# A change to a kernel

A Trainium2 kernel in raw Bass. Each change is traced through the code before it is run; then its result is given, and at the end why.

## The inputs

From the reference program:

~~~python
D_MODEL = 1024
BATCH = 1
SEQ = 512
DEPTH = 1
HEAD_DIM = 64
NSA_HEADS = 8
NSA_KV_HEADS = 2
NSA_GROUP = NSA_HEADS // NSA_KV_HEADS
CMP_BLOCK = 32
CMP_STRIDE = 16
CMP_HIDDEN = 256
SLC_BLOCK = 64
N_SELECT = 16
WINDOW = 512
NSA_Q_BLOCK = 64
N_BRANCH = 3
CONV_CHANNELS = 256
CONV_WIDTH = 31
GLA_HEADS = 4
GLA_KEY_DIM = 128
GLA_VALUE_DIM = 256
GLA_GATE_RANK = 16
GLA_TAU = 16.0
GLA_CHUNK = 64
REL_BUCKETS = 32
REL_MAX_DIST = 128
D_FF = -(-8 * D_MODEL // (3 * 256)) * 256
PLE_DIM = 256
EPS = 1e-6
NEG = -1e30
BIG = 1e30
D_MIX = NSA_HEADS * HEAD_DIM + CONV_CHANNELS + GLA_VALUE_DIM
IN_SPLITS = (
    NSA_HEADS * HEAD_DIM,
    NSA_KV_HEADS * HEAD_DIM, NSA_KV_HEADS * HEAD_DIM,
    NSA_KV_HEADS * HEAD_DIM, NSA_KV_HEADS * HEAD_DIM,
    NSA_KV_HEADS * HEAD_DIM, NSA_KV_HEADS * HEAD_DIM,
    NSA_HEADS * N_BRANCH,
    2 * CONV_CHANNELS,
    GLA_KEY_DIM, GLA_KEY_DIM, GLA_VALUE_DIM,
    GLA_GATE_RANK,
    GLA_VALUE_DIM,
)
D_IN = sum(IN_SPLITS)
def setup_inputs(seed=0):
    out = dict(first_inputs(seed))
    for name, value in second_inputs(seed + 1).items():
        if name != "x":
            out[name + "_2"] = value
    return out
def setup_inputs(seed=0):
    import zlib
    import numpy as np
    out = dict(_drawn_inputs(seed))
    spreads = {}
    factors = {'cmp_pos_k': 24.436,
     'cmp_b1_k': 64.0,
     'cmp_pos_v': 3.146,
     'cmp_b1_v': 8.0,
     'conv_b': 5.1,
     'conv_ln_g': 3.04,
     'conv_ln_b': 8.0,
     'gla_b_alpha': 8.0,
     'gla_norm_g': 3.86,
     'ple_norm_g': 6.85,
     'ctx_2': 3.646,
     'c_ctx_2': 5.158,
     'norm1_g_2': 3.135,
     'norm2_g_2': 15.519,
     'decay_w2_2': 46.031,
     'iclr_a2_2': 7.875,
     'k_k_2': 200.0,
     'k_a_2': 5.39,
     'gn_g_2': 64.0,
     'gn_b_2': 200.0,
     'fourier_g_2': 40.168,
     'ffn_conv_b_2': 38.456}
    for name, (base, spread) in spreads.items():
        noise = np.random.default_rng([zlib.crc32(name.encode()), seed]).standard_normal(out[name].shape)
        drawn = base * np.exp(spread * noise) if base else spread * noise
        out[name] = jnp.asarray(drawn.astype(out[name].dtype))
    for name, factor in factors.items():
        out[name] = (out[name] * factor).astype(out[name].dtype)
    return out
~~~

## The kernel

This version passes the check below. Parts that the changes do not touch are left out, as marked.

~~~python
import math
from contextlib import ExitStack, contextmanager
import numpy as np
import concourse.bass as bass
from concourse import mybir
F32 = mybir.dt.float32
ALU = mybir.AluOpType
ACT = mybir.ActivationFunctionType
AX = mybir.AxisListType
P = 128
D = 1024
KT = D // P
S = 512
CTX = 256
T2 = CTX + S
EPS = 1e-6
NEG = -1e30
NPAIR = 4
QT = S // P
NCMP = S // 16 - 1
CONV_W = 31
FT = 2816 // P
C = 64
NCH = S // C
# ... lines 25 to 31 stand in the diff
_last, _turns = [-1] * NWIDE, [0] * NWIDE
for _n, _c in STREAM:
    UNIT0[_n] = NUNITS
    for _ in range(_c):
        _s = min(range(NWIDE if _n in WIDE else NSLOTS), key=lambda k: _last[k])
        _turns[_s] += 1
        SLOT.append(_s)
        TURN.append(_turns[_s])
        FREED.append(_last[_s] + 1)
        _last[_s] = NUNITS
        NUNITS += 1
HALF = FT // 2
CHUNKS = [(0, 4), (4, 8), (8, 11)]
ADA1 = [2 if _n < 6 else 1 for _n in range(FT)]
def pair_unit(n):
    return UNIT0["ffn1"] + 2 * n + sum(ADA1[:n + 1])
# ... lines 48 to 60 left out
class Steps:
    def __init__(self, eng, sem):
        self.eng, self.sem, self.total, self.index, self.per = eng, sem, 0, None, 0
    def did(self, ins):
        ins.then_inc(self.sem, 1)
        self.total += 1
    def wait(self, engine=None):
        value = self.total if self.index is None else self.index * self.per + self.total
        (engine or self.eng).wait_ge(self.sem, value)
    def did_but(self, n, make):
        value = self.total - n
        self.eng.wait_ge(self.sem, value if self.index is None else self.index * self.per + value)
        self.did(make())
    def link(self, ins):
        self.did(ins)
        self.wait()
    @contextmanager
    def loop(self, n, per):
        with self.eng.Fori(0, n) as i:
            start, self.index, self.per = self.total, i, per
            yield i
            assert self.total - start == per, (self.total - start, per)
        self.index, self.total = None, start + n * per
class Events:
    def __init__(self, sem, tag, orders, alone=()):
        self.sem_of, self.first, self.given = {}, {}, {}
        for engine, order in orders.items():
# ... lines 88 to 106 left out
def build(nc, A, out, upto=99, dump=None):
    with ExitStack() as ctx:
        sem_of = {}
        def sem(name):
            if name not in sem_of:
                sem_of[name] = ctx.enter_context(nc.semaphore(name))
            return sem_of[name]
        SB_COLS = 53200
        mem = ctx.enter_context(nc.sbuf_tensor("mem", [P, SB_COLS], F32))
        psum = ctx.enter_context(nc.psum_tensor("psum", [P, 8, 512], F32))
        ps = [psum[:, b, :] for b in range(8)]
# ... lines 118 to 123 left out
            def take(self, *dims):
                n = int(np.prod(dims))
                assert self.at + n <= self.end, (self.at, n, self.end)
                ap = mem[:, self.at:self.at + n]
                self.at += n
                if len(dims) == 1:
                    return ap
                names = "abcd"[:len(dims)]
                return ap.rearrange(f"p ({' '.join(names)}) -> p {' '.join(names)}",
                                    **dict(zip(names, dims)))
# ... lines 134 to 136 left out
        ring = base.take(4, 8, P)
# ... lines 138 to 142 left out
        hT = base.take(KT, T2)
        sqr = base.take(KT, S)
        mod = base.take(48, 2)
# ... lines 146 to 175 left out
        bias = Region(wn.offset, wn.offset + 8 * S).take(8, S)
# ... lines 177 to 188 left out
        low = [r_att.take(2) for _ in range(2)]
# ... lines 190 to 221 left out
        ring2 = r2.take(NWIDE - NSLOTS, 8, P)
        hX = [hT[:, 0:4, S:T2], hT[:, 4:8, S:T2], r2.take(4, CTX)]
# ... lines 224 to 233 left out
        units_done = sem("units_done")
        landed = [sem(f"landed{j}") for j in range(NWIDE)]
        stage_done = sem("stage_done")
# ... lines 237 to 240 left out
        def stage(f):
            if len(built) < upto:
                built.append(f)
                stages.append([f()])
            return f
        def joined(f):
            if len(built) < upto:
                built.append(f)
                stages[-1].append(f())
            return f
        def run(eng, key, steps):
            for n, parts in enumerate(stages):
                if n:
                    eng.wait_ge(stage_done, 4 * n)
                for part in parts:
                    if key in part:
                        part[key](eng, steps)
                eng.drain().then_inc(stage_done, 1)
        def load(eng, name, dst, src):
            eng.dma_start(dst, src).then_inc(sem("ld_" + CHAINS.get(name, (name,))[0]), 16)
            loaded[name] = True
        def arrived(eng, *names):
            for name in names:
# ... lines 264 to 270 stand in the diff
            for j in range(count):
                unit_landed(pe, u0 + j)
                use(held(u0 + j), j).then_inc(units_done, 1)
        def product(pe, w, rhs, dst, ready=None):
            for k in range(8):
                if ready:
                    ready(pe, k)
                last = pe.matmul(dst, w[:, k, :], rhs(k), start=(k == 0), stop=(k == 7))
            return last
        def linear_pe(pe, u0, count, rhs, bank_free, banks=4, ready=None):
            def use(w, j):
                pe.wait_ge(bank_free, j + 1)
                return product(pe, w, rhs, ps[j % banks], ready)
            per_unit(pe, u0, count, use)
        norms, residuals = [0, 0, None, 0], [0]
        norm_sems = [sem("norm_" + x) for x in ("squared", "added", "summed", "rooted", "scaled", "shifted")]
        def norm(src, dst, g, n=S, shift=None, source=None, pooled=True, before_sum=None, after_sum=None,
                 rows=None, late_rows=None, columns=None, folded=False, order=range(KT)):
            squared, added, summed, rooted, scaled, shifted = norm_sems
# ... lines 290 to 293 left out
            sums = norms[3] = norms[3] + pooled
            def act(eng, steps):
                if r:
                    eng.wait_ge(summed, r)
                else:
                    eng.wait_ge(sem("eps_set"), 1)
                for k in order:
                    if source:
                        source(eng, k)
                    if folded:
                        eng.activation(dst(k), src(k), ACT.Copy, scale=g(k)).then_inc(scaled, 1)
                    eng.activation(sqr[:, k, 0:n], src(k), ACT.Square).then_inc(squared, 1)
                if rows:
                    rows(eng)
                eng.wait_ge(summed, r + 1)
                steps.link(eng.activation(rstd2[:, 0:n], ps[7][:, 0:n], ACT.Ln, scale=1.0 / D, bias=eps))
                eng.activation(rstd[:, 0:n], rstd2[:, 0:n], ACT.Exp, scale=-0.5).then_inc(rooted, 1)
                if late_rows:
                    late_rows(eng)
                if shift is not None:
                    for k in range(KT):
                        eng.wait_ge(scaled, KT * r + k + 1)
                        eng.activation(dst(k), dst(k), ACT.Identity, bias=shift(k)).then_inc(shifted, 1)
            def pool(eng, steps):
# ... lines 318 to 320 left out
                eng.sem_inc(added, 1)
# ... lines 322 to 347 left out
        def normed(order=range(KT)):
            s, n = norms[2]
            def ready(eng, k):
                eng.wait_ge(s, n + order.index(k) + 1)
# ... lines 352 to 390 left out
        def norm1():
            squared, added_, summed, rooted, scaled, shifted = norm_sems
# ... lines 393 to 415 left out
            def sums(eng):
# ... lines 417 to 435 left out
        def front():
            free, swap, blocked, cleared = sem("in1_free"), sem("cmp_swap"), sem("cmp_blocked"), sem("cmp_cleared")
            u0 = UNIT0["in1"]
            ready = normed()
            slot_of = {name: k for k, name in enumerate(SLOTS)}
            def bank(name):
# ... lines 442 to 630 left out
                load(eng, "bias", bias, bias_tiles.rearrange("h p t -> p h t"))
# ... lines 632 to 670 left out
            def dve(eng, steps):
# ... lines 672 to 694 left out
                    eng.tensor_tensor(gl_k, gl_t[2], zT[:, ZGK, :], ALU.mult).then_inc(fr.of("laid"), 1)
# ... lines 696 to 701 left out
                def taps():
                    for m in range(2):
                        eng.memset(cvh[:, m, 0:CONV_W - 1], 0.0)
                        taken(eng, f"ca{m}")
                        steps.did(eng.tensor_tensor(cvh[:, m, CONV_W - 1:CONV_W - 1 + S], zT[:, ZCU + m, :], cvt[:, m, :],
                                                    ALU.mult))
                    steps.wait()
                    for k in range(CONV_W):
                        for m in range(2):
                            w = col("conv_w", 2 * k + m)
                            if k == 0:
                                steps.did(eng.tensor_scalar(cva[:, m, :], cvh[:, m, 0:S], w, col("conv_b", m), ALU.mult, ALU.add))
                                continue
                            tap = lambda: eng.scalar_tensor_tensor(cva[:, m, :], cvh[:, m, k:k + S], w, cva[:, m, :],
                                                                   ALU.mult, ALU.add)
                            if k < CONV_W - 1:
                                steps.did_but(1, tap)
                            else:
                                if m == 0:
                                    steps.wait()
                                tap().then_inc(fr.of("convolved"), 1)
                def states():
# ... lines 724 to 731 left out
                    for n in range(1, NCH - 1):
                        ins = eng.scalar_tensor_tensor(gl_st[:, n + 1, :], gl_st[:, n, :], gl_dn[:, n:n + 1], gl_st[:, n + 1, :],
# ... lines 734 to 945 left out
                def keep(u):
                    n = P if order[u][1] is None else nkeys(u)
                    eng.wait_ge(turned, u + 1)
                    for g in range(2):
                        last = eng.copy(pt[u % 2][g][:, 0:n], ps[4 + g][:, 0:n])
                    last.then_inc(kept, 1)
# ... lines 952 to 1006 left out
        def ada_columns(eng, steps, turn, lo, hi, banks, gained):
            eng.wait_ge(turned_, turn)
            for n, at in enumerate(range(lo, hi, 16)):
                to = min(at + 16, hi)
# ... lines 1011 to 1019 left out
        def residual(tag, rhs, ktiles=8, gate=None, ready=None, primed=False, before=None, after=None):
            free = sem("residual_free")
            u0, per, r = UNIT0[tag], -(-ktiles // 8), 12 * residuals[0]
# ... lines 1023 to 1035 left out
            def dve(eng, steps):
# ... lines 1037 to 1040 left out
                for m in range(8):
                    eng.wait_ge(units_done, u0 + 4 * (per - 1) + m % 4 + 1 + 4 * per * (m // 4))
                    x = xT[:, m, :]
                    if gate is None:
                        ins = eng.tensor_tensor(x, x, ps[m % 4], ALU.add)
                    else:
                        ins = eng.scalar_tensor_tensor(x, ps[m % 4], gate(m), x, ALU.mult, ALU.add)
# ... lines 1048 to 1056 left out
        PAIRED = (0, 4, 1, 5, 2, 6, 3, 7)
        folds = []
        hX_put = sem("f1_x_put")
# ... lines 1060 to 1070 left out
        def lay_weights(eng, done, base, w1, w2, to, nk):
            at = (slice(None), slice(0, nk), slice(None))
            hi = (slice(None), slice(4, 4 + nk), slice(None))
            eng.tensor_tensor(to[:, 0][at], w2[at], w2[hi], ALU.add).then_inc(done, 1)
            eng.tensor_tensor(to[:, 2][at], w1[at], w2[at], ALU.subtract).then_inc(done, 1)
            eng.wait_ge(done, base + 1)
            eng.tensor_tensor(to[:, 1][at], to[:, 0][at], w1[at], ALU.subtract).then_inc(done, 1)
        def lay_last_weights(eng, done, base, w1, to, nk):
            at = (slice(None), slice(0, nk), slice(None))
            eng.wait_ge(done, base + 3)
            eng.tensor_tensor(to[:, 3][at], w1[:, 4:4 + nk, :], to[:, 1][at], ALU.subtract).then_inc(done, 1)
# ... lines 1082 to 1089 left out
        f1_sums = sem("weights_laid")
        weights_laid = [4 * FT]
# ... lines 1092 to 1099 left out
        def out1():
            def after(eng, steps, m):
                if m == 7:
                    lay_tokens(eng, steps, 7)
                    return
                lay_tokens(eng, steps, m)
                if m == 6:
                    pair_sums(eng, 0)
                    pair_last_sum(eng, 0)
# ... lines 1109 to 1112 left out
        def norm_ffn():
            parts, sums, rooted = norm(lambda k: xT[:, k, :], lambda k: hT[:, k, 0:S], lambda k: col("ffn_g", k),
# ... lines 1115 to 1119 left out
        def ffn1():
            made, kept, taken, scaled, silued, multiplied = (sem("f1_" + x) for x in (
                "made", "kept", "taken", "scaled", "silued", "multiplied"))
            ready = normed()
            sums, rooted = folds[-1]
            out_added = added()
            def bank_y(n):
                return ps[n % 2][:, 0:CTX]
            def bank_z(n):
                return ps[2 + n % 2][:, 0:CTX]
            bank_x = ps[6][:, 0:CTX]
            order = [(kind, n) for step in range(FT + 1) for kind, n in
                     (("11", step), ("s1", step), ("s4", step - 1), ("s2", step), ("12", step)) if 0 <= n < FT]
            def after(kind, n):
                return order.index((kind, n)) + 1
            def pe(eng, steps):
                def half(dst, w, rhs, start=True, stop=True, before=None):
                    for k in range(4):
                        if before:
                            before(k)
                        last = eng.matmul(dst, w[:, k, :], rhs(k), start=start and k == 0, stop=stop and k == 3,
                                          skip_group_check=True)
                    return last
# ... lines 1143 to 1148 left out
                def p12(n):
                    if n:
                        eng.wait_ge(taken, 4 * (n - 1) + 1)
                    half(bank_x, held(pair_unit(n))[:, 4:8], lambda k: hT[:, 4 + k, 0:CTX],
                         before=lambda k: ready(eng, 4 + k)).then_inc(made, 1)
# ... lines 1154 to 1159 left out
                def s1(n):
# ... lines 1161 to 1163 left out
                    half(bank_z(n), wsum[:, n % 2, 0], lambda k: hX[0][:, k, :], stop=False,
                         before=lambda k: eng.wait_ge(hX_put, k + 1)).then_inc(made, 1)
                def s2(n):
                    eng.wait_ge(f1_sums, 4 * n + 3)
                    eng.wait_ge(kept, 3 * n + 1)
                    half(bank_y(n), wsum[:, n % 2, 1], lambda k: hX[1][:, k, :], start=False, stop=False,
                         before=lambda k: eng.wait_ge(hX_put, 4 + 3 * k + 1)).then_inc(made, 1)
                def s3(n):
                    eng.wait_ge(f1_sums, 4 * n + 4)
                    eng.wait_ge(kept, 3 * n + 2)
                    half(bank_y(n), wsum[:, n % 2, 2], lambda k: hT[:, k, CTX:S], start=False, stop=False,
                         before=lambda k: eng.wait_ge(hX_put, 4 + 3 * k + 2)).then_inc(units_done, 1)
                def s4(n):
# ... lines 1177 to 1198 left out
            def act(eng, steps):
                load(eng, "pT", pT, A["pT"])
                rows = 0
                for n in range(FT):
# ... lines 1203 to 1222 left out
                    eng.copy(tail, bank_y(n)).then_inc(kept, 1)
# ... lines 1224 to 1230 left out
            def dve(eng, steps):
                def place(n, side):
                    return upT[:, side, :] if n % 2 else actT[:, n // 2 + HALF * side, :]
                def scale(t, r, n, count):
                    eng.wait_ge(taken, count)
                    eng.tensor_tensor(t, t, r, ALU.mult).then_inc(scaled, 1)
                for n in range(FT + 1):
                    m = n - 1
                    if n:
                        eng.wait_ge(kept, 3 * m + 3)
                        eng.wait_ge(made, after("s1", m))
                        eng.tensor_tensor(place(m, 1)[:, CTX:S], bank_z(m), tail, ALU.add).then_inc(taken, 1)
                        eng.wait_ge(units_done, pair_unit(m) + 2)
                        if m == 0:
                            rooted(eng)
                        eng.tensor_tensor(place(m, 1)[:, 0:CTX], bank_y(m), rstd[:, 0:CTX], ALU.mult).then_inc(taken, 1)
# ... lines 1247 to 1249 left out
                        eng.wait_ge(made, after("s4", m))
                        eng.tensor_tensor(place(m, 0)[:, CTX:S], bank_z(m), mid, ALU.add).then_inc(taken, 1)
                        scale(place(m, 0), rstd, m, 4 * m + 4)
                    if n + 1 < FT:
                        pair_sums(eng, n + 1)
                        pair_last_sum(eng, n + 1)
                    if n and m % 2:
                        q = m // 2
                        eng.wait_ge(taken, 4 * m + 3)
                        for side in (1, 0):
                            eng.wait_ge(silued, 2 * q + 2 - side)
                            eng.wait_ge(scaled, 2 * m + 2 - side)
                            g = actT[:, q + HALF * side, :]
                            eng.tensor_tensor(g, g, upT[:, side, :], ALU.mult).then_inc(multiplied, 1)
                    if n == 7:
                        ctx_root(eng, steps)
                    if n < FT:
                        eng.wait_ge(made, after("12", n))
                        eng.wait_ge(kept, 3 * n + 1)
                        eng.tensor_tensor(place(n, 0)[:, 0:CTX], bank_x, head, ALU.add).then_inc(taken, 1)
            def pool(eng, steps):
                for q in range(HALF):
# ... lines 1272 to 1278 stand in the diff
            pairs_done[0] += 4
            u0 = UNIT0[tag]
            p1, u2, u3 = work
            a, b, c, d = (ps[k] for k in banks)
            lo, hi = slice(0, CTX), slice(CTX, S)
            def unit(j):
                return u0 + per * j + per - 2
            def pe(eng, steps):
                for j in range(12):
                    m, (k0, k1) = j // 3, CHUNKS[j % 3]
                    u, to = unit(j), sums[:, j % 2]
                    first, last_ = j % 3 == 0, j % 3 == 2
                    def part(dst, w, rhs, opens, closes):
                        for k in range(k1 - k0):
                            ins = eng.matmul(dst, w[:, k, :], rhs(k0 + k), start=opens and first and k == 0,
                                             stop=closes and last_ and k == k1 - k0 - 1,
                                             skip_group_check=True)
# ... lines 1296 to 1299 left out
                    if j == 0 and before:
                        before(eng)
                    if between:
                        between(eng, j)
                    if m == 0:
                        eng.wait_ge(act_laid, laid + 4 * k1)
                    unit_landed(eng, u)
                    freed(2)
                    if first and m:
                        eng.wait_ge(kept, r + m)
                    part(a[:, lo], held(u), lambda k: low(k)[:, lo], True, False)
                    ins = part(a[:, hi], held(u)[:, 4:8], lambda k: high(k)[:, lo], False, True)
                    if last_:
                        ins.then_inc(made, 1)
                    freed(4)
                    eng.wait_ge(summed, s0 + 4 * j + 3)
                    part(b[:, lo], to[:, 1], lambda k: extras[:, 1, k, :], True, False)
                    ins = part(b[:, hi], to[:, 2], lambda k: low(k)[:, hi], False, True)
# ... lines 1318 to 1323 stand in the diff
                    if last_:
                        ins.then_inc(made, 1)
                    freed(11)
                    unit_landed(eng, u + 1)
                    part(d[:, lo], held(u + 1)[:, 4:8], lambda k: extras[:, 2, k, :], True, True).then_inc(units_done, 1)
            def weights(eng, j):
                n = CHUNKS[j % 3][1] - CHUNKS[j % 3][0]
                unit_landed(eng, unit(j))
                unit_landed(eng, unit(j) + 1)
                if j >= 2:
                    eng.wait_ge(units_done, unit(j - 2) + 2)
                lay_weights(eng, summed, s0 + 4 * j, held(unit(j)), held(unit(j) + 1), sums[:, j % 2], n)
                lay_last_weights(eng, summed, s0 + 4 * j, held(unit(j)), sums[:, j % 2], n)
            def dve(eng, steps):
                def add(x, src, m):
                    if gate:
                        eng.scalar_tensor_tensor(x, src, gate(m), x, ALU.mult, ALU.add).then_inc(taken, 1)
# ... lines 1341 to 1346 stand in the diff
                    m = j // 3
                    t = 11 * (r + m)
                    x, y = xT[:, m, :], xT[:, m + 4, :]
                    eng.wait_ge(made, 3 * (r + m) + 1)
                    eng.wait_ge(kept, r + m + 1)
                    add(x[:, lo], a[:, lo], m)
                    eng.wait_ge(taken, t + 1)
                    add(x[:, lo], a[:, hi], m)
                    if j < 11:
                        weights(eng, j + 1)
                    eng.wait_ge(made, 3 * (r + m) + 2)
                    eng.tensor_tensor(u2, b[:, lo], p1, ALU.add).then_inc(taken, 1)
                    eng.wait_ge(taken, t + 3)
                    eng.tensor_tensor(u3, b[:, hi], u2, ALU.add).then_inc(taken, 1)
                    add(x[:, hi], u2, m)
                    eng.wait_ge(taken, t + 4)
                    add(y[:, hi], u3, m + 4)
                    add(y[:, lo], u3, m + 4)
                    eng.wait_ge(made, 3 * (r + m) + 3)
                    eng.wait_ge(taken, t + 5)
                    add(x[:, hi], c[:, lo], m)
# ... lines 1368 to 1371 left out
                    eng.wait_ge(units_done, unit(j) + 2)
                    add(y[:, lo], d[:, lo], m + 4)
            def copy(eng, m):
                eng.wait_ge(made, 3 * (r + m) + 1)
                if r + m:
                    eng.wait_ge(taken, 11 * (r + m - 1) + 3)
                eng.copy(p1, a[:, lo]).then_inc(kept, 1)
# ... lines 1379 to 1382 left out
        def down1():
            def between(eng, j):
                ada_units(eng, 28 + j, 1)
            def before(eng):
                eng.wait_ge(sem("f1_taken"), 4 * (FT - 1) + 1)
            pe, dve, copy, source, weights = paired_residual(
# ... lines 1389 to 1406 left out
        def norm_ple():
# ... lines 1408 to 1413 left out
            parts, sums, rooted = norm(lambda k: xT[:, k, :], lambda k: hT[:, k, CTX:T2], lambda k: col("ple_g", k),
# ... lines 1415 to 1418 left out
        def ple_project():
            u0 = UNIT0["pleproj"]
# ... lines 1421 to 1435 left out
        def ple_gate():
            rescaled, sig, mixed = sem("pg_rescaled"), sem("pg_sig"), sem("pg_mixed")
            squared, added_, summed, rooted, scaled, shifted, fin_rooted, fin_put = (sem("fin_" + x) for x in (
                "squared", "added", "summed", "rooted", "scaled", "shifted", "rooted2", "put"))
            u0 = UNIT0["ple"]
            at = (0, 2, 3, 6, 8, 10, 12, 14)
            between = ((40,), (), (41, 42), (43,), (44,), (45,), (46,), (47,))
            ready = normed(PAIRED)
# ... lines 1444 to 1570 left out
        def project2():
            free, free_ctx, tapped = sem("in2_free"), sem("in2_free_ctx"), sem("in2_tapped")
            scaled_, squared, summed, logged, rooted, made = (sem("kk_" + x) for x in (
                "scaled", "squared", "summed", "logged", "rooted", "made"))
            folded = sem("fo_folded")
            u0 = UNIT0["in2"]
            ready = normed()
# ... lines 1578 to 1584 left out
            def pieces(m):
                q, hp = m // 4, m % 4
                dst = (rC, kC, vC)[q]
                lo = 0 if q == 0 else 4
# ... lines 1589 to 1712 left out
        def mix():
# ... lines 1714 to 1717 left out
            GROUPS = [("a", 0), ("a", 1), ("w", 0), ("a", 2), ("w", 1), ("a", 3), ("w", 2), ("w", 3)]
# ... lines 1719 to 1868 left out
        def rwkv():
# ... lines 1870 to 2191 left out
            def act(eng, steps):
# ... lines 2193 to 2203 left out
                def keep(n, d, it):
                    s, q = st_[d], e[d]
                    eng.wait_ge(q["made"], 10 * it + n + 1)
                    eng.copy(split(s["Z"]), heads(E_[d])).then_inc(q["kept"], 1)
# ... lines 2208 to 2322 left out
        gcen = Region(kka[0].offset, kka[0].offset + 4 * S).take(4, S)
# ... lines 2324 to 2330 left out
        def rwkv_out():
# ... lines 2332 to 2338 left out
            def act(eng, steps):
# ... lines 2340 to 2349 left out
                for hp in range(4):
                    eng.activation(groot[hp], groot[hp], ACT.Exp, scale=-0.5).then_inc(e.of("rooted"), 1)
            def pe(eng, steps):
                for hp in range(4):
                    eng.matmul(chunked(ps[hp]), ones64, sig[0][:, 4:12, hp, :], start=True, stop=True).then_inc(e.of("mean"), 1)
                for hp in range(4):
                    eng.wait_ge(*e("squared", hp + 1))
                    eng.matmul(ps[4 + hp], ones64, gsq[:, hp, :], start=True, stop=True).then_inc(e.of("summed"), 1)
                for hp in range(4):
                    eng.wait_ge(*e("keyed", hp + 1))
                    eng.wait_ge(*e("centred", hp + 1))
# ... lines 2361 to 2363 left out
                eng.wait_ge(*e("gate", 1))
                for hp in range(4):
                    eng.wait_ge(*e("logged", hp + 1))
                    eng.matmul(ps[4 + hp], g2w[:, hp * P:(hp + 1) * P], gsig, start=True, stop=True).then_inc(e.of("gated"), 1)
            def dve(eng, steps):
                for hp in range(4):
                    eng.wait_ge(*e("mean", hp + 1))
                    eng.scalar_tensor_tensor(chunked(gcen[:, hp, :]), chunked(ps[hp]), -1.0 / 64, sig[0][:, 4:12, hp, :],
                                             ALU.mult, ALU.add).then_inc(e.of("centred"), 1)
# ... lines 2373 to 2376 left out
                eng.wait_ge(*e("centred", 4))
                for hp in range(4):
# ... lines 2379 to 2381 left out
                    steps.did(eng.tensor_tensor(chunked(rwT[:, hp, :]), chunked(ps[hp]), vC[:, 4:12, hp, :], ALU.mult))
                    steps.link(eng.scalar_tensor_tensor(g, g, col("gn_g", hp), groot[hp], ALU.mult, ALU.mult))
                    steps.link(eng.scalar_tensor_tensor(rwT[:, hp, :], g, col("gn_b", hp), rwT[:, hp, :], ALU.add, ALU.add))
                    eng.wait_ge(*e("gated", hp + 1))
                    eng.tensor_tensor(rwT[:, hp, :], rwT[:, hp, :], ps[4 + hp], ALU.mult).then_inc(e.of("read_out"), 1)
                    eng.wait_ge(*e("read_out", hp + 1))
                    eng.sem_inc(sem("residual_free"), 1)
                arrived(eng, "x_back")
            rw_ready.append(e("read_out", 0))
            return dict(act=act, pe=pe, dve=dve)
        @joined
        def out2():
            s, n = rw_ready[0]
            def ready(eng, k):
                if k >= 4:
                    eng.wait_ge(s, n + k - 3)
            return residual("out2", lambda k: fT[:, k, :] if k < 4 else rwT[:, k - 4, :], gate=lambda m: mod[:, 16 + m, 0:1],
                            ready=ready, primed=True)
# ... lines 2400 to 2496 stand in the diff
                source(eng, k)
            down2_added.append(added)
            return dict(pe=pe, dve=dve)
        @joined
        def norm_final2():
            return norm(lambda k: xT[:, k, :], lambda k: xT[:, k, :], lambda k: col("fin2_g", k), source=down2_added[0],
                        order=PAIRED)
        named = dict(locals())
        @block.tensor
        def _(eng):
            run(eng, "pe", Steps(eng, sem("pe_steps")))
        @block.vector
        def _(eng):
            run(eng, "dve", Steps(eng, sem("dve_steps")))
        @block.scalar
        def _(eng):
            run(eng, "act", Steps(eng, sem("act_steps")))
        @block.gpsimd
        def _(eng):
            run(eng, "pool", Steps(eng, sem("pool_steps")))
        @block.sync
        def _(eng):
            for f in first_loads:
                f(eng, None)
# ... lines 2521 to 2526 stand in the diff
            if out is not None:
                scaled, n0 = norms[2]
                for k in range(KT):
                    eng.wait_ge(scaled, n0 + k + 1)
                    eng.dma_start(out[:, k, :], xT[:, k, :]).then_inc(sem("stored"), 16)
            eng.wait_ge(stage_done, 4 * len(stages))
            for n, (name, dst) in enumerate(dump or []):
                eng.dma_start(dst, named[name]).then_inc(sem("dumped"), 16)
            if out is not None:
                eng.wait_ge(sem("stored"), 16 * KT)
            if dump:
                arrived(eng, *loaded)
                eng.wait_ge(sem("dumped"), 16 * len(dump))
def _paired(w, rows):
    w = w.reshape(FT, P, 8, P)[list(rows)].transpose(2, 0, 1, 3)
    units = np.zeros((4, 3, 2, P, 8, P), np.float32)
    for c, (lo, hi) in enumerate(CHUNKS):
        for side in range(2):
            for half in range(2):
                units[:, c, side, :, 4 * half:4 * half + hi - lo] = \
# ... lines 2547 to 2559 left out
def layout(x):
# ... lines 2561 to 2579 left out
    units["ple"] = _tiles(g["ple_w_gate"][0])
    ada = g["ada_w_2"][0].reshape(4, 2, P, 12, 512).transpose(3, 0, 2, 1, 4).reshape(48, P, 8, P)
    at = np.cumsum([0] + ADA1)
# ... lines 2583 to 2585 left out
    ple = list(units["ple"])
# ... lines 2587 to 2621 left out
    before, upto = s < t, s <= t
# ... lines 2623 to 2657 left out
~~~

## The check

Each version is built for the chip and then run in the instruction-level simulator with its race detector on. The run must end, and the outputs must be finite and agree with the reference within bounds. A version can fail by a data race, a semaphore race, a deadlock, NaN or inf, wrong values, a read of memory that it has not written, or a refusal by the build. The simulator fills memory that was never written with NaN and refuses most reads of bytes that still belong to an earlier tile.

## Change 1, to the kernel above

~~~diff
--- before.py
+++ after.py
@@ -25,7 +25,7 @@
 TOEP = 639
 STREAM = [("in1", 17), ("out1", 8), ("ffn1", 2 * FT + 28), ("down1", 36), ("pleproj", 2),
           ("ple", 16), ("in2", 19), ("out2", 8), ("ffn2", 2 * FT), ("down2", 24)]
-WIDE = ("ffn1", "down1", "pleproj", "ple")
+WIDE = ("ffn1", "down1", "pleproj", "ple", "ffn2", "down2")
 NSLOTS, NWIDE = 4, 6
 UNIT0, NUNITS = {}, 0
 SLOT, TURN, FREED = [], [], []
@@ -264,7 +264,9 @@
                 chain, count = CHAINS.get(name, (name, LOADS.get(name, 1)))
                 eng.wait_ge(sem("ld_" + chain), 16 * count)
         def held(n):
-            return ring[:, SLOT[n]] if SLOT[n] < NSLOTS else ring2[:, SLOT[n] - NSLOTS]
+            if SLOT[n] < NSLOTS:
+                return ring[:, SLOT[n]]
+            return (ring2 if n < UNIT0["ffn2"] else ring3)[:, SLOT[n] - NSLOTS]
         def unit_landed(eng, n):
             eng.wait_ge(landed[SLOT[n]], 16 * TURN[n])
         def per_unit(pe, u0, count, use):
@@ -1272,7 +1274,8 @@
                     eng.wait_ge(multiplied, 2 * q + 2)
                     lay_products(eng, 4 * q, actT[:, q, :], actT[:, q + HALF, :], actX[:, :, q, :])
             return dict(pe=pe, act=act, dve=dve, pool=pool)
-        def paired_residual(tag, per, low, high, extras, laid, sums, work, banks, before=None, between=None, gate=None):
+        def paired_residual(tag, per, low, high, extras, laid, sums, work, banks, before=None, between=None, gate=None,
+                            ahead=1, third=None):
             made, taken, kept = (sem("paired_" + x) for x in ("made", "taken", "kept"))
             summed, s0, r = f1_sums, weights_laid[0], pairs_done[0]
             weights_laid[0] += 48
@@ -1318,6 +1321,8 @@
                     if last_:
                         ins.then_inc(made, 1)
                     freed(10)
+                    if j == 0 and third:
+                        third(eng)
                     eng.wait_ge(summed, s0 + 4 * j + 4)
                     part(c[:, lo], to[:, 0], lambda k: extras[:, 0, k, :], True, False).then_inc(units_done, 1)
                     ins = part(c[:, hi], to[:, 3], lambda k: high(k)[:, hi], False, True)
@@ -1341,6 +1346,10 @@
                     else:
                         eng.tensor_tensor(x, x, src, ALU.add).then_inc(taken, 1)
                 for j in range(12):
+                    if j + 1 < ahead:
+                        continue
+                    if j + 1 == ahead > 1:
+                        eng.wait_ge(summed, s0 + 4 * ahead)
                     if j % 3 < 2:
                         weights(eng, j + 1)
                         continue
@@ -2400,97 +2409,203 @@
         @joined
         def norm_ffn2():
             return norm(lambda k: xT[:, k, :], lambda k: hT[:, k, 0:S], lambda k: gains[:, 2, k:k + 1], source=added(),
-                        rows=lambda eng: eng.sem_inc(sem("f2_free"), 4),
                         shift=lambda k: mod[:, 24 + k, 0:1])
         r11 = base.remainder()
         act2T = r11.take(FT, S)
-        pad = r11.take(4, 10, 66)
-        cacc = r11.take(4, 8, 64)
-        csil = r11.take(2, S)
         act2X = r11.take(3, HALF, CTX)
+        hX2 = hX[:2] + [r11.take(4, CTX)]
+        cacc = r11.take(2, 2, 8, 64)
+        csil = r11.take(S)
+        parts2 = [r11.take(CTX) for _ in range(3)]
+        r11.at = gcen.offset + 4 * S
         wsum2 = r11.take(2, 4, 4, P)
-        down2_work = [r11.take(CTX) for _ in range(3)]
+        ring3 = r11.take(NWIDE - NSLOTS, 8, P)
+        parts2 += [r11.take(CTX) for _ in range(5)]
+        head2, mid2, tail2, five2 = (parts2[2 * k:2 * k + 2] for k in range(4))
+        down2_work = [hX2[2][:, k, :] for k in range(3)]
         down2_first, down2_added = [], []
         fcw = cols[:, COL0["fc_w"]:COL0["fc_w"] + 396].rearrange("p (k t) -> p k t", k=9)
         fcb = cols[:, COL0["fc_b"]:COL0["fc_b"] + 44]
         @joined
         def ffn2():
-            free, padded, convolved, silued, conv_used, used = (sem("f2_" + x) for x in (
-                "free", "padded", "convolved", "silued", "conv_used", "used"))
-            u0 = UNIT0["ffn2"]
-            NI = FT // 2
+            made, kept, taken, centred, convolved, silued, gated = (sem("f2_" + x) for x in (
+                "made", "kept", "taken", "centred", "convolved", "silued", "gated"))
+            u0, hx0, s0 = UNIT0["ffn2"], 4 * KT // 2, weights_laid[0]
+            weights_laid[0] += 4 * (FT - 1)
             ready = normed()
+            lo, hi = slice(0, CTX), slice(CTX, S)
+            def bank_y(n):
+                return ps[n % 3]
+            def bank_z(n):
+                return ps[3 + n % 3]
+            def bank_x(n):
+                return ps[6 + n % 2][:, lo]
+            kinds = ("11", "s1", "s2", "12", "s4")
+            def after(kind, n):
+                return 5 * (n - 1) + kinds.index(kind) + 1
             def pe(eng, steps):
-                linear_pe(eng, u0, 2 * FT, lambda k: hT[:, k, 0:S], free, ready=ready)
+                def half(dst, w, rhs, start=True, stop=True):
+                    for k in range(4):
+                        last = eng.matmul(dst, w[:, k, :], rhs(k), start=start and k == 0, stop=stop and k == 3,
+                                          skip_group_check=True)
+                    return last
+                unit_landed(eng, u0)
+                product(eng, held(u0), lambda k: hT[:, k, 0:S], bank_z(0), ready).then_inc(units_done, 1)
+                unit_landed(eng, u0 + 1)
+                product(eng, held(u0 + 1), lambda k: hT[:, k, 0:S], bank_y(0)).then_inc(units_done, 1)
+                for n in range(1, FT):
+                    u, y, z, ws = u0 + 2 * n, bank_y(n), bank_z(n), wsum2[:, n % 2]
+                    summed = s0 + 4 * (n - 1)
+                    unit_landed(eng, u)
+                    if n >= 3:
+                        eng.wait_ge(convolved, 2 * (n - 3) + 2)
+                    half(y[:, lo], held(u), lambda k: hT[:, k, lo], stop=False).then_inc(made, 1)
+                    eng.wait_ge(f1_sums, summed + 1)
+                    eng.wait_ge(hX_put, hx0 + 4)
+                    half(z[:, hi], ws[:, 0], lambda k: hX2[0][:, k, :], stop=False).then_inc(made, 1)
+                    eng.wait_ge(f1_sums, summed + 3)
+                    eng.wait_ge(hX_put, hx0 + 8)
+                    eng.wait_ge(kept, 4 * (n - 1) + 1)
+                    half(y[:, lo], ws[:, 1], lambda k: hX2[1][:, k, :], start=False, stop=False).then_inc(made, 1)
+                    if n >= 3:
+                        eng.wait_ge(taken, 3 * (n - 3) + 2)
+                    half(bank_x(n), held(u)[:, 4:8], lambda k: hT[:, 4 + k, lo]).then_inc(made, 1)
+                    eng.wait_ge(f1_sums, summed + 4)
+                    eng.wait_ge(hX_put, hx0 + 16)
+                    eng.wait_ge(kept, 4 * (n - 1) + 3)
+                    half(y[:, lo], ws[:, 2], lambda k: hT[:, k, hi], start=False, stop=False).then_inc(units_done, 1)
+                    half(z[:, hi], ws[:, 3], lambda k: hT[:, 4 + k, hi], start=False).then_inc(made, 1)
+                    unit_landed(eng, u + 1)
+                    eng.wait_ge(kept, 4 * (n - 1) + 4)
+                    half(y[:, lo], held(u + 1)[:, 4:8], lambda k: hX2[2][:, k, :], start=False).then_inc(units_done, 1)
             def act(eng, steps):
-                def grids(i, f):
-                    for j in (2 * f, 2 * f + 1):
-                        eng.wait_ge(units_done, u0 + 4 * i + j + 1)
-                        eng.wait_ge(conv_used, 4 * i + j + 1)
-                        eng.copy(pad[:, j, 1:9, 1:65], ps[j].rearrange("p (y x) -> p y x", y=8)).then_inc(padded, 1)
-                        eng.wait_ge(padded, 4 * i + j + 1)
-                        eng.sem_inc(free, 1)
-                def silu(i, f):
-                    eng.wait_ge(convolved, 4 * i + 2 * f + 1)
-                    eng.wait_ge(used, 2 * i + f + 1)
-                    eng.activation(csil[:, f, :], cacc[:, 2 * f].rearrange("p y x -> p (y x)"), ACT.Silu,
-                                   bias=fcb[:, bass.ds(2 * i + f, 1)]).then_inc(silued, 1)
-                grids(0, 0)
-                with eng.Fori(0, NI - 1) as i:
-                    for f in range(2):
-                        grids(i + f, 1 - f)
-                        silu(i, f)
-                grids(NI - 1, 1)
-                silu(NI - 1, 0)
-                silu(NI - 1, 1)
+                def centre(n):
+                    for side, bank in ((0, bank_z(n)), (1, bank_y(n))):
+                        if n == 0:
+                            eng.wait_ge(units_done, u0 + side + 1)
+                        else:
+                            eng.wait_ge(taken, 3 * (n - 1) + 2 + side)
+                        if n >= 2:
+                            eng.wait_ge(gated, n - 1)
+                        eng.activation(cacc[:, n % 2, side].rearrange("p y x -> p (y x)"), bank, ACT.Copy,
+                                       scale=fcw[:, 4, n + FT * side:n + FT * side + 1]).then_inc(centred, 1)
+                def silu(n):
+                    eng.wait_ge(convolved, 2 * n + 1)
+                    if n:
+                        eng.wait_ge(gated, n)
+                    eng.activation(csil, cacc[:, n % 2, 0].rearrange("p y x -> p (y x)"), ACT.Silu,
+                                   bias=fcb[:, n:n + 1]).then_inc(silued, 1)
+                def keep(to, src, n):
+                    if n >= 3:
+                        eng.wait_ge(taken, 3 * (n - 3) + 3)
+                    eng.copy(to[n % 2], src).then_inc(kept, 1)
+                for n in range(1, FT):
+                    eng.wait_ge(made, after("11", n))
+                    keep(head2, bank_y(n)[:, lo], n)
+                    centre(n - 1)
+                    eng.wait_ge(made, after("s1", n))
+                    keep(five2, bank_z(n)[:, hi], n)
+                    if n >= 2:
+                        silu(n - 2)
+                    eng.wait_ge(made, after("s2", n))
+                    keep(mid2, bank_y(n)[:, lo], n)
+                    eng.wait_ge(units_done, u0 + 2 * n + 1)
+                    keep(tail2, bank_y(n)[:, lo], n)
+                centre(FT - 1)
+                silu(FT - 2)
+                silu(FT - 1)
             def dve(eng, steps):
-                def taps(i, f):
-                    for j in (2 * f, 2 * f + 1):
-                        eng.wait_ge(padded, 4 * i + j + 1)
-                    for tap in range(9):
-                        for j in (2 * f, 2 * f + 1):
-                            w = fcw[:, tap, bass.ds(2 * i + f + FT * (j % 2), 1)]
-                            src = pad[:, j, tap // 3:tap // 3 + 8, tap % 3:tap % 3 + 64]
-                            if tap == 0:
-                                steps.did(eng.tensor_scalar(cacc[:, j], src, w, None, ALU.mult))
+                def tokens():
+                    for q in range(4):
+                        ready(eng, q)
+                        eng.tensor_tensor(hX2[0][:, q, :], hT[:, q, hi], hT[:, q, lo], ALU.subtract).then_inc(hX_put, 1)
+                    for q in range(4):
+                        ready(eng, 4 + q)
+                        eng.wait_ge(hX_put, hx0 + q + 1)
+                        eng.tensor_tensor(hX2[1][:, q, :], hT[:, 4 + q, hi], hX2[0][:, q, :], ALU.subtract)\
+                           .then_inc(hX_put, 1)
+                    for q in range(4):
+                        eng.wait_ge(hX_put, hx0 + 4 + q + 1)
+                        eng.tensor_tensor(hX2[2][:, q, :], hT[:, 4 + q, lo], hX2[1][:, q, :], ALU.subtract)\
+                           .then_inc(hX_put, 1)
+                    eng.wait_ge(units_done, u0 + 2)
+                    for q in range(4):
+                        eng.tensor_tensor(hT[:, q, hi], hT[:, 4 + q, hi], hT[:, q, hi], ALU.subtract).then_inc(hX_put, 1)
+                def quarters(n):
+                    y, z = bank_y(n), bank_z(n)
+                    eng.wait_ge(kept, 4 * (n - 1) + 3)
+                    eng.wait_ge(made, after("s4", n))
+                    eng.tensor_tensor(z[:, hi], z[:, hi], mid2[n % 2], ALU.add).then_inc(taken, 1)
+                    eng.tensor_tensor(z[:, lo], bank_x(n), head2[n % 2], ALU.add).then_inc(taken, 1)
+                    eng.wait_ge(kept, 4 * (n - 1) + 4)
+                    eng.wait_ge(units_done, u0 + 2 * n + 2)
+                    eng.tensor_tensor(y[:, hi], five2[n % 2], tail2[n % 2], ALU.add).then_inc(taken, 1)
+                def gate(n):
+                    eng.wait_ge(convolved, 2 * n + 2)
+                    eng.wait_ge(silued, n + 1)
+                    eng.scalar_tensor_tensor(act2T[:, n, :], cacc[:, n % 2, 1].rearrange("p y x -> p (y x)"),
+                                             fcb[:, FT + n:FT + n + 1], csil, ALU.add, ALU.mult).then_inc(gated, 1)
+                def convolve(n, between):
+                    taps = [tap for tap in range(9) if tap != 4]
+                    for t, tap in enumerate(taps):
+                        dy, dx = tap // 3 - 1, tap % 3 - 1
+                        to = (slice(None), slice(max(0, -dy), 8 - max(0, dy)), slice(max(0, -dx), 64 - max(0, dx)))
+                        of = (slice(None), slice(max(0, dy), 8 + min(0, dy)), slice(max(0, dx), 64 + min(0, dx)))
+                        for side, bank in ((0, bank_z(n)), (1, bank_y(n))):
+                            acc = cacc[:, n % 2, side][to]
+                            src = bank.rearrange("p (y x) -> p y x", y=8)[of]
+                            w = fcw[:, tap, n + FT * side:n + FT * side + 1]
+                            def add():
+                                return eng.scalar_tensor_tensor(acc, src, w, acc, ALU.mult, ALU.add)
+                            if t == 0:
+                                eng.wait_ge(centred, 2 * n + side + 1)
+                                steps.did(add())
+                            elif tap == 8:
+                                eng.wait_ge(steps.sem, steps.total - 1 + side)
+                                add().then_inc(convolved, 1)
                             else:
-                                steps.did_but(1, lambda: eng.scalar_tensor_tensor(cacc[:, j], src, w, cacc[:, j],
-                                                                                  ALU.mult, ALU.add))
-                    steps.wait()
-                    eng.sem_inc(conv_used, 2)
-                    eng.sem_inc(convolved, 2)
-                def gated(i, f):
-                    eng.wait_ge(silued, 2 * i + f + 1)
-                    eng.scalar_tensor_tensor(act2T[:, bass.ds(2 * i + f, 1), :].rearrange("p a t -> p (a t)"),
-                                             cacc[:, 2 * f + 1].rearrange("p y x -> p (y x)"),
-                                             fcb[:, bass.ds(FT + 2 * i + f, 1)], csil[:, f, :], ALU.add, ALU.mult)\
-                       .then_inc(used_dve, 1)
-                    eng.wait_ge(used_dve, 2 * i + f + 1)
-                    eng.sem_inc(used, 1)
-                steps.link(eng.memset(pad, 0.0))
-                eng.sem_inc(conv_used, 4)
-                eng.sem_inc(used, 2)
-                taps(0, 0)
-                with steps.loop(NI - 1, 36) as i:
-                    for f in range(2):
-                        taps(i + f, 1 - f)
-                        gated(i, f)
-                down2_first[0](eng)
-                taps(NI - 1, 1)
-                gated(NI - 1, 0)
-                gated(NI - 1, 1)
+                                steps.did_but(1, add)
+                        if t in between:
+                            between[t]()
+                tokens()
+                for n in range(FT):
+                    between = {}
+                    if n:
+                        between[2] = lambda: gate(n - 1)
+                    if n + 1 < FT:
+                        between[5] = lambda: quarters(n + 1)
+                    convolve(n, between)
+                gate(FT - 1)
             def pool(eng, steps):
-                for i in range(NI):
-                    eng.wait_ge(used_dve, 2 * i + 2)
+                def products(i):
+                    eng.wait_ge(gated, 2 * i + 2)
                     lay_products(eng, 4 * (HALF + i), act2T[:, 2 * i, :], act2T[:, 2 * i + 1, :], act2X[:, :, i, :])
-            used_dve = sem("f2_act")
+                for n in range(1, FT):
+                    u = u0 + 2 * n
+                    unit_landed(eng, u)
+                    unit_landed(eng, u + 1)
+                    if n >= 3:
+                        eng.wait_ge(made, after("s4", n - 2))
+                    lay_weights(eng, f1_sums, s0 + 4 * (n - 1), held(u), held(u + 1), wsum2[:, n % 2], 4)
+                    lay_last_weights(eng, f1_sums, s0 + 4 * (n - 1), held(u), wsum2[:, n % 2], 4)
+                    if n >= 5 and n % 2:
+                        products((n - 5) // 2)
+                for j in range(2):
+                    eng.wait_ge(made, after("s4", FT - 2 + j))
+                    down2_first[0](eng, j)
+                for i in range(HALF - 2, HALF):
+                    products(i)
             return dict(pe=pe, act=act, dve=dve, pool=pool)
         @joined
         def down2():
+            def before(eng):
+                eng.wait_ge(sem("f2_convolved"), 2 * (FT - 3) + 2)
+            def third(eng):
+                eng.wait_ge(sem("f2_taken"), 3 * (FT - 2) + 2)
             pe, dve, copy, source, weights = paired_residual(
                 "down2", 2, lambda k: act2T[:, 2 * k, :], lambda k: act2T[:, 2 * k + 1, :], act2X, 4 * HALF, wsum2, down2_work,
-                (4, 5, 7, 6), gate=lambda m: mod[:, 40 + m, 0:1])
-            down2_first.append(lambda eng: weights(eng, 0))
+                (1, 4, 7, 6), before=before, gate=lambda m: mod[:, 40 + m, 0:1], ahead=2, third=third)
+            down2_first.append(weights)
             def added(eng, k):
                 if k < 4:
                     copy(eng, k)
@@ -2521,6 +2636,8 @@
             for n in range(1, NUNITS):
                 if n == UNIT0["ffn1"]:
                     eng.wait_ge(stage_done, 4)
+                if n == UNIT0["ffn2"]:
+                    eng.wait_ge(stage_done, 8)
                 if FREED[n]:
                     eng.wait_ge(units_done, FREED[n])
                 eng.dma_start(held(n), units[n]).then_inc(landed[SLOT[n]], 16)
~~~

### Trace

1. Hunks in the diff's order.
- `WIDE` gains "ffn2" and "down2": `SLOT`, `TURN`, `FREED` and `landed[4..5]` change for those units.
- `held`: slots 4 and 5 map to `ring3` from `UNIT0["ffn2"]` on.
- `paired_residual`: new `ahead`, `third`; one wait in `pe`, a skip and a wait on `summed` in `dve`.
- `norm_ffn2` drops its `f2_free` increment. `r11` is laid out again: `act2T`, `act2X`, `hX2`, `cacc`, `csil`, `parts2`, then from `gcen.offset + 4 * S` `wsum2`, `ring3` and more `parts2`.
- `ffn2` is rewritten as seven half products per tile on `ps[0..7]`, with new semaphores.
- `down2`: banks (1, 4, 7, 6), `before`, `third`, `ahead=2`.
- sync: a wait `stage_done` 8 before the first ffn2 unit.

2. Algebra. `held(u)` is side 0 (A11 = k 0..3, A12 = k 4..7) and `held(u+1)` is side 1 (A21, A22). `lay_weights` gives S1 = A21+A22, S2 = S1−A11, S3 = A11−A21, and `lay_last_weights` S4 = A12−S2. `tokens` gives T1 = B12−B11, T2 = B22−T1, `hX2[2]` = B21−T2 = −T4, and T3 = B22−B12 in place. y lo accumulates P1 (`head2`), +P6 (`mid2`), +P7 (`tail2`), −P4 = C21. z hi holds P5 (`five2`), +P3, then +mid = C12. z lo = P2+head = C11; y hi = P5+tail = C22. All four are right. Side 0 is z, as the deleted `fcw` index `2 * i + f + FT * (j % 2)` had it, and unit order u0+2n+side is unchanged.

3. `hX_put` base: `hx0` = 16. In ffn1 the waits `hX_put, k + 1` and `4 + 3 * k + 1`, `+ 2` imply 4 + 3·4 = 16 increments, so 16 agrees. ffn2 adds 4+4+4+4, and the waits hx0+4, +8, +16 match T1, T2 and T3. T3 overwrites `hT[q, hi]`, which the plain n=0 products read: `eng.wait_ge(units_done, u0 + 2)` orders it. Later reads of hi in the lower half want T3, and s4 reads `hT[4+k, hi]`, which is untouched.

4. PSUM reuse for y/z. n=0: z=ps[3], y=ps[0]; n=1: 4 and 1; n=2: 5 and 2; n=3 reuses 3 and 0 after `convolved` ≥ 2. That value comes from both tap-8 instructions, which wait for earlier taps through `steps.total - 1 + side`; `centre(0)` precedes the taps. For n=21 the wait is 38, tile 18. The first writes follow `ready`, hence the norm's sum, which needs every out2 residual, and its Ln read of ps[7], which precedes the shift. Closed.

5. Within tile n, bank y: P1, ACT head, P6 after `kept` 4(n−1)+1, ACT mid, P7 after +3, ACT tail after `units_done` u0+2n+1, P4 after +4, then the DVE write of y hi after `units_done` u0+2n+2. Bank z: P5, ACT five (kept +2), P3 after +3, the DVE adds after `made` s4, and ACT `centre` side 0 after `taken` 3(n−1)+2. Side 1 needs +3. The first tap on each bank waits `centred` 2n+side+1. No two engines share a bank. `first_mm` on y lo clears bits only, and the Skill's PSUM page says data stays; no accumulating matmul later hits y hi or z lo without a new start.

6. bank_x: n=3 reuses ps[7] of n=1 after `taken` ≥ 2, the second quarter of tile 1. n=21 waits 56 = 3·18+2, tile 19. `made` is five a tile in the order 11, s1, s2, 12, s4, agreeing with `kinds`; s3 and the last product count in `units_done`.

7. SBUF reuse. `keep` n waits `taken` 3(n−2), so the two copies of `head2` and the rest suffice. `centre(n)` waits `gated` n−1, thus gate(n−2). `silu(n)` waits gate(n−1) before rewriting `csil`. `wsum2[:, n % 2]` waits s4 of n−2, its last reader.

8. Could the loops deadlock? DVE convolve(n): gate(n−1) at t=2 needs ACT silu(n−1), in ACT trip n+1 behind centre(n) and five(n+1). centre(n) needs quarters(n), issued in convolve(n−1); five(n+1) needs PE s1(n+1), which needs `convolved` of n−2 and Pool weights after s4(n−1). silu(n−1) needs gate(n−2), already issued. Quarters(n+1) at t=5 needs PE n+1, whose bank x needs quarters(n−1). First trip: convolve(0) needs centre(0), which stands before five(1); PE 1 needs `tokens`, already done. Last: `centre(FT - 1)` needs quarters(21) from convolve(20), then silu(20), gate(20), silu(21), gate(21). No cycle. Pool's products at n=5 wait `gated` 2, always behind.

9. Tap dependencies: sides alternate, so `did_but(1, add)` waits for the previous add of the same side. Borders: dy=−1 gives rows 1..7 from 0..6, dy=1 rows 0..6 from 1..7; the centre tap 4 covers the whole of `cacc` first. That replaces `pad`. The add has one PSUM input and one SBUF input, fp32 output: legal.

10. Units. Slots 4 and 5 are the oldest, so ffn2 starts in `ring3`. u is freed by s3, which waited `f1_sums` summed+4, after all Pool reads of both units; u+1 by the last product. `ring3` is filled only after the eighth out2 unit was issued on sync, and that needs out2's fourth unit freed. Every out2 unit uses `ready` for k ≥ 4, so rwkv_out's `read_out` is complete. What remains live is what out2 reads, such as `fT` and `rwT`; where these lie is left out, as are the stage marks behind `stage_done, 8`. No printed line shows an overlap or an unreachable stage count.

11. Is `wsum2` written too early? Pool waits `landed` only, but its norm part comes first in the program and needs the squares of k = 0..6, after the first seven residuals, so rwkv_out has ended and only out2's last unit may still run. The two parts of `r11` meet at `gcen.offset + 2048`: the first is 11264+8448+1024+2048+512+768 = 24064 columns, the second 4096+2048+1280 = 7424. `r11`'s start and `kka`'s offset are left out, so no sum can be formed.

12. down2. a=ps[1], b=ps[4] belonged to tile 19: `before` waits `convolved` 40. c=ps[7] and d=ps[6] belonged to x of tiles 21 and 20: `third` waits `taken` 62, the x read of tile 21. Tiles 20 and 21 stay on 2, 5, 0, 3. `down2_work` lies over `hX2[2]`, whose last PE read precedes the first `paired_made`.

13. `f1_sums`: ffn2 adds 4·21 = 84, and down2's s0 follows. Pool lays j=0 after s4(20) (half 0) and j=1 after s4(21) (half 1). DVE skips j=0, waits s0+8 at j=1, then lays weights 2: the increments of two engines are ordered. down1 with `ahead=1` skips nothing. Pool makes products 0..8 in the loop at n=5..21 odd, 9 and 10 at the end; PE waits them by `act_laid`. Down2 units 0..3 need ffn2 units up to 41 freed, which PE does without Pool's later work.

14. Weighing: no fault stands. The riskiest new access is the DMA into `ring3`, held by `FREED` through out2's units and `eng.wait_ge(stage_done, 8)`; its placement against unseen regions is the remaining doubt. Among printed lines the riskiest is bank reuse at down2, closed by `before` and `third`. The forecast is a pass.

Verdict before the run: it passes the check (chance of passing: 77 in 100).

### Result

The version passed the check. It also gave the right result on a Trainium2 chip.

## Why change 1 passed

A near version failed with a data race:

~~~text
PsumBankConflict: PSUM bank conflict (core 0): PE WRITE(psum) and the earlier DVE READ(psum) both use PSUM bank 1, partitions 0-31, and nothing orders them: the earlier instruction is DVE instruction #1816 and engine PE is only synchronized with DVE instructions through #1815.
[cut]
~~~

From that version to this one:

~~~diff
--- before.py
+++ after.py
@@ -1276,5 +1276,5 @@
             return dict(pe=pe, act=act, dve=dve, pool=pool)
         def paired_residual(tag, per, low, high, extras, laid, sums, work, banks, before=None, between=None, gate=None,
-                            ahead=1):
+                            ahead=1, third=None):
             made, taken, kept = (sem("paired_" + x) for x in ("made", "taken", "kept"))
             summed, s0, r = f1_sums, weights_laid[0], pairs_done[0]
@@ -1322,4 +1322,6 @@
                         ins.then_inc(made, 1)
                     freed(10)
+                    if j == 0 and third:
+                        third(eng)
                     eng.wait_ge(summed, s0 + 4 * j + 4)
                     part(c[:, lo], to[:, 0], lambda k: extras[:, 0, k, :], True, False).then_inc(units_done, 1)
@@ -2597,7 +2599,11 @@
         @joined
         def down2():
+            def before(eng):
+                eng.wait_ge(sem("f2_convolved"), 2 * (FT - 3) + 2)
+            def third(eng):
+                eng.wait_ge(sem("f2_taken"), 3 * (FT - 2) + 2)
             pe, dve, copy, source, weights = paired_residual(
                 "down2", 2, lambda k: act2T[:, 2 * k, :], lambda k: act2T[:, 2 * k + 1, :], act2X, 4 * HALF, wsum2, down2_work,
-                (1, 4, 7, 6), gate=lambda m: mod[:, 40 + m, 0:1], ahead=2)
+                (1, 4, 7, 6), before=before, gate=lambda m: mod[:, 40 + m, 0:1], ahead=2, third=third)
             down2_first.append(weights)
             def added(eng, k):
~~~

The easiest place to break is the handover of PSUM banks from ffn2 to down2, whose outputs are (1, 4, 7, 6). Tile 19 holds y in `ps[1]` and z in `ps[4]`, because 19 % 3 = 1. The DVE taps read both banks directly.

PE's last ffn2 wait on `convolved`, at n = 21, is 2·18 + 2 = 38, which covers tile 18 only. Its waits on `kept` reach a little further: ACT's trip 21 runs `silu(19)`, which waits `convolved` 39, before `mid2` and `tail2`. That orders side 0 of tile 19 but leaves the side 1 tap 8, the last read of `ps[1]`, unordered.

The near version lacked `before`, and its message fits: PE's write to bank 1 is synchronized through #1815, and the DVE read is #1816. Those are likely the side 0 and side 1 tap-8 instructions of tile 19; the message does not name the source lines.

`eng.wait_ge(sem("f2_convolved"), 2 * (FT - 3) + 2)` waits 40, both sides of tile 19. `third` waits `taken` 62, past the read of tile 21's `ps[7]`; no run of a version lacking only `third` is shown.

The deciding rule is the Skill's PSUM page: two engines must not access one bank and quadrant at once. The message enforces it by asking for an order.

The trace in hindsight. The forecast was right. Step 12 decided it: tile 19 sits on banks 1 and 4, `before` waits 40, and `third` waits 62, all of which recount correctly. It did not say how close the order came without `before`: ACT's wait at 39 already covered side 0, so only the side 1 read was open. Steps 10 and 11 rested on left-out placements, including what lies under `ring3` and where `r11` starts; the simulator pass and the correct chip result settle those doubts for this layout and run.

To carry over. When a following phase reuses PSUM banks that another engine reads directly, find the last reader of each bank and check that the writer's wait covers that very instruction, not merely its twin on the other side.
